# Final phase: issue order of the attention-output loads on the sync queue, and when GpSimd adds the first residual half

A Trainium2 kernel in raw Bass, reviewed for correctness before it was run.

## The reference

~~~python
import math
import jax, jax.numpy as jnp
from jax import lax
import numpy as np
D_MODEL = 1024
BATCH = 1
SEQ = 1024
DEPTH = 1
DEC_BATCH = 1
DEC_SEQ = 512
PAST_LEN = 128
PLE_DIM = 256
ATTN_WIDTH = D_MODEL // 2
LRU_WIDTH = D_MODEL - ATTN_WIDTH
N_HEADS = 8
HEAD_V = ATTN_WIDTH // N_HEADS
HEAD_QK = HEAD_V // 2
ATTN_SCALE = HEAD_QK ** -0.5
Q_BLOCK = 128
N_BUCKETS = 32
MAX_DIST = 128
LRU_BLOCKS = 8
LRU_BW = LRU_WIDTH // LRU_BLOCKS
LRU_C = 8.0
CONV_W = 4
CONV_LEFT = 2
IN_COLS = 4 * ATTN_WIDTH + 2 * LRU_WIDTH
EPS = 1e-6
kernel_name = "hybrid_diffattn_rglru_encoder"
def rms_norm(x, g):
    xf = x.astype(jnp.float32)
    y = xf * lax.rsqrt(jnp.mean(xf * xf, axis=-1, keepdims=True) + EPS)
    return (y * g.astype(jnp.float32)).astype(x.dtype)
def t5_bucket(rel):
    half = N_BUCKETS // 2
    max_exact = half // 2
    ret = jnp.where(rel > 0, half, 0)
    n = jnp.abs(rel)
    nf = jnp.maximum(n, 1).astype(jnp.float32)
    large = max_exact + (jnp.log(nf / max_exact) / math.log(MAX_DIST / max_exact)
                         * (half - max_exact)).astype(jnp.int32)
    large = jnp.minimum(large, half - 1)
    return ret + jnp.where(n < max_exact, n, large)
def diff_attention(q, k, v, q_norm, k_norm, lam, sub_norm, lam_init, rel_bias):
    B, S = q.shape[0], q.shape[1]
    qf = rms_norm(q, q_norm).astype(jnp.float32) * ATTN_SCALE
    kf = rms_norm(k, k_norm).astype(jnp.float32)
    vf = v.astype(jnp.float32)
    nb = S // Q_BLOCK
    qb = qf.reshape(B, nb, Q_BLOCK, N_HEADS, 2, HEAD_QK).transpose(1, 0, 2, 3, 4, 5)
    kpos = jnp.arange(S, dtype=jnp.int32)
    tbl = rel_bias.astype(jnp.float32)
    def one_block(args):
        qblk, j = args
        qpos = j * Q_BLOCK + jnp.arange(Q_BLOCK, dtype=jnp.int32)
        bias = tbl[t5_bucket(kpos[None, :] - qpos[:, None])]
        bias = jnp.transpose(bias, (2, 0, 1))
        s = jnp.einsum('bqhcd,bkhcd->bhcqk', qblk, kf) + bias[None, :, None]
        pr = jax.nn.softmax(s, axis=-1)
        w = pr[:, :, 0] - lam * pr[:, :, 1]
        return jnp.einsum('bhqk,bkhe->bqhe', w, vf)
    o = lax.map(one_block, (qb, jnp.arange(nb, dtype=jnp.int32)))
    o = o.transpose(1, 0, 2, 3, 4).reshape(B, S, N_HEADS, HEAD_V)
    o = rms_norm(o, sub_norm) * (1.0 - lam_init)
    return o.reshape(B, S, ATTN_WIDTH).astype(q.dtype)
def _lin_combine(c1, c2):
    a1, b1 = c1
    a2, b2 = c2
    return a1 * a2, a2 * b1 + b2
def rg_lru_branch(x, conv_w, conv_b, w_a, b_a, w_x, b_x, lru_lambda):
    B, S, W = x.shape
    xf = x.astype(jnp.float32)
    xp = jnp.pad(xf, ((0, 0), (CONV_LEFT, CONV_W - 1 - CONV_LEFT), (0, 0)))
    cw = conv_w.astype(jnp.float32)
    y = conv_b.astype(jnp.float32) + sum(xp[:, t:t + S] * cw[t] for t in range(CONV_W))
    yb = y.reshape(B, S, LRU_BLOCKS, LRU_BW)
    out = jnp.zeros_like(y)
    for d in range(2):
        r = jax.nn.sigmoid(jnp.einsum('bsni,nij->bsnj', yb, w_a[d].astype(jnp.float32)).reshape(B, S, W)
                           + b_a[d].astype(jnp.float32))
        i = jax.nn.sigmoid(jnp.einsum('bsni,nij->bsnj', yb, w_x[d].astype(jnp.float32)).reshape(B, S, W)
                           + b_x[d].astype(jnp.float32))
        log_a = -LRU_C * r * jax.nn.softplus(-lru_lambda[d].astype(jnp.float32))
        a = jnp.exp(log_a)
        bterm = jnp.sqrt(-jnp.expm1(2.0 * log_a)) * (i * y)
        _, hs = lax.associative_scan(_lin_combine, (a, bterm), reverse=(d == 1), axis=1)
        out = out + hs
    return out.astype(x.dtype)
def run_trunk(x, p, g_norm, w_in, q_norm, k_norm, lam_q1, lam_k1, lam_q2, lam_k2, sub_norm,
              rel_bias, conv_w, conv_b, w_a, b_a, w_x, b_x, lru_lambda, w_out, w_ple, w_pg, g_ple):
    B, S, _ = x.shape
    h = x
    for l in range(DEPTH):
        lam_init = 0.8 - 0.6 * math.exp(-0.3 * l)
        u = rms_norm(h, g_norm[l])
        z = jnp.einsum('bsd,dc->bsc', u, w_in[l])
        A = ATTN_WIDTH
        q = z[..., 0:A].reshape(B, S, N_HEADS, 2, HEAD_QK)
        k = z[..., A:2 * A].reshape(B, S, N_HEADS, 2, HEAD_QK)
        v = z[..., 2 * A:3 * A].reshape(B, S, N_HEADS, HEAD_V)
        g_att = z[..., 3 * A:4 * A]
        xr = z[..., 4 * A:4 * A + LRU_WIDTH]
        g_lru = z[..., 4 * A + LRU_WIDTH:]
        lam = (jnp.exp(jnp.sum(lam_q1[l].astype(jnp.float32) * lam_k1[l].astype(jnp.float32)))
               - jnp.exp(jnp.sum(lam_q2[l].astype(jnp.float32) * lam_k2[l].astype(jnp.float32)))
               + lam_init)
        o_att = diff_attention(q, k, v, q_norm[l], k_norm[l], lam, sub_norm[l], lam_init, rel_bias)
        o_lru = rg_lru_branch(xr, conv_w[l], conv_b[l], w_a[l], b_a[l], w_x[l], b_x[l], lru_lambda[l])
        mix = jnp.concatenate([o_att * jax.nn.silu(g_att), o_lru * jax.nn.silu(g_lru)], axis=-1)
        h = h + jnp.einsum('bsc,cd->bsd', mix, w_out[l])
        e = jnp.einsum('bsp,pd->bsd', p[l], w_ple[l]) * jax.nn.sigmoid(
            jnp.einsum('bsd,de->bse', h, w_pg[l]))
        h = h + rms_norm(e, g_ple[l])
    return h
def setup_inputs(seed: int = 0) -> dict:
    key = jax.random.key(seed)
    ks = jax.random.split(key, 32)
    f32 = jnp.float32
    nrm = lambda k, s, sc: jax.random.normal(k, s, f32) * sc
    a0 = jax.random.uniform(ks[20], (DEPTH, 2, LRU_WIDTH), f32, 0.9, 0.999)
    s0 = a0 ** (1.0 / LRU_C)
    lru_lambda = jnp.log(s0) - jnp.log1p(-s0)
    return {
        "x_prompt": nrm(ks[0], (BATCH, SEQ, D_MODEL), 1.0),
        "x_sample": nrm(ks[1], (DEC_BATCH, DEC_SEQ, D_MODEL), 1.0),
        "p_prompt": nrm(ks[2], (DEPTH, BATCH, SEQ, PLE_DIM), 1.0),
        "p_sample": nrm(ks[3], (DEPTH, DEC_BATCH, DEC_SEQ, PLE_DIM), 1.0),
        "g_norm": 1.0 + nrm(ks[4], (DEPTH, D_MODEL), 0.02),
        "w_in": nrm(ks[5], (DEPTH, D_MODEL, IN_COLS), D_MODEL ** -0.5),
        "q_norm": 1.0 + nrm(ks[6], (DEPTH, HEAD_QK), 0.02),
        "k_norm": 1.0 + nrm(ks[7], (DEPTH, HEAD_QK), 0.02),
        "lam_q1": nrm(ks[8], (DEPTH, HEAD_QK), 0.1),
        "lam_k1": nrm(ks[9], (DEPTH, HEAD_QK), 0.1),
        "lam_q2": nrm(ks[10], (DEPTH, HEAD_QK), 0.1),
        "lam_k2": nrm(ks[11], (DEPTH, HEAD_QK), 0.1),
        "sub_norm": 1.0 + nrm(ks[12], (DEPTH, HEAD_V), 0.02),
        "rel_bias": nrm(ks[13], (N_BUCKETS, N_HEADS), 0.5),
        "conv_w": nrm(ks[14], (DEPTH, CONV_W, LRU_WIDTH), CONV_W ** -0.5),
        "conv_b": nrm(ks[15], (DEPTH, LRU_WIDTH), 0.01),
        "w_a": nrm(ks[16], (DEPTH, 2, LRU_BLOCKS, LRU_BW, LRU_BW), LRU_BW ** -0.5),
        "b_a": nrm(ks[17], (DEPTH, 2, LRU_WIDTH), 0.1),
        "w_x": nrm(ks[18], (DEPTH, 2, LRU_BLOCKS, LRU_BW, LRU_BW), LRU_BW ** -0.5),
        "b_x": nrm(ks[19], (DEPTH, 2, LRU_WIDTH), 0.1),
        "lru_lambda": lru_lambda,
        "w_out": nrm(ks[21], (DEPTH, ATTN_WIDTH + LRU_WIDTH, D_MODEL), (ATTN_WIDTH + LRU_WIDTH) ** -0.5),
        "w_ple": nrm(ks[22], (DEPTH, PLE_DIM, D_MODEL), PLE_DIM ** -0.5),
        "w_pg": nrm(ks[23], (DEPTH, D_MODEL, D_MODEL), D_MODEL ** -0.5),
        "g_ple": 1.0 + nrm(ks[24], (DEPTH, D_MODEL), 0.02),
    }
def reference(x_prompt, x_sample, p_prompt, p_sample, g_norm, w_in, q_norm, k_norm,
              lam_q1, lam_k1, lam_q2, lam_k2, sub_norm, rel_bias, conv_w, conv_b,
              w_a, b_a, w_x, b_x, lru_lambda, w_out, w_ple, w_pg, g_ple):
    y_prompt = run_trunk(x_prompt, p_prompt, g_norm, w_in, q_norm, k_norm, lam_q1, lam_k1,
                         lam_q2, lam_k2, sub_norm, rel_bias, conv_w, conv_b, w_a, b_a, w_x,
                         b_x, lru_lambda, w_out, w_ple, w_pg, g_ple)
    y_sample = run_trunk(x_sample, p_sample, g_norm, w_in, q_norm, k_norm, lam_q1, lam_k1,
                         lam_q2, lam_k2, sub_norm, rel_bias, conv_w, conv_b, w_a, b_a, w_x,
                         b_x, lru_lambda, w_out, w_ple, w_pg, g_ple)
    return (y_prompt, y_sample)
_drawn_inputs = setup_inputs
def setup_inputs(seed=0):
    import zlib
    import numpy as np
    out = dict(_drawn_inputs(seed))
    spreads = {}
    factors = {'g_norm': 4.446,
     'q_norm': 8.0,
     'k_norm': 8.0,
     'lam_q1': 5.955,
     'lam_k1': 8.0,
     'lam_q2': 2.747,
     'lam_k2': 4.581,
     'sub_norm': 31.708,
     'b_a': 7.87,
     'b_x': 6.099,
     'g_ple': 34.016,
     'conv_b': 5.393}
    for name, (base, spread) in spreads.items():
        noise = np.random.default_rng([zlib.crc32(name.encode()), seed]).standard_normal(out[name].shape)
        drawn = base * np.exp(spread * noise) if base else spread * noise
        out[name] = __import__('jax').numpy.asarray(drawn.astype(out[name].dtype))
    for name, factor in factors.items():
        out[name] = (out[name] * factor).astype(out[name].dtype)
    return out
~~~

## The kernel before

This version passed the check below.

Parts that the change does not touch are left out, as marked.

~~~python
from contextlib import ExitStack
import numpy as np
import concourse.bass as bass
from concourse import mybir
F32 = mybir.dt.float32
F32R = mybir.dt.float32r
ALU = mybir.AluOpType
ACT = mybir.ActivationFunctionType
AX = mybir.AxisListType
ds = bass.ds
P = 128
D = 1024
KC = D // P
LONG, SHORT = 1024, 512
T = LONG + SHORT
NT = T // P
NB = T // 512
HEADS, HV, HQ = 8, 64, 32
A = HEADS * HV
W = D - A
LC = W // P
PLE = 256
PC = PLE // P
EPS = 1e-6
ATTN_SCALE = HQ ** -0.5
LAM_INIT = 0.8 - 0.6 * 1.0
LRU_C = 8.0
NBUCKET = 32
LINE = 2048
PAIRS = NT // 2
H1 = D // 2
XPAD = 2 + LONG + 1 + 2 + SHORT + 1
YLEN = XPAD - 3
GAP0, GAP1 = LONG, LONG + 3
YS = GAP1
# ... lines 36 to 45 left out
def encoder_layer(nc, x, x_t, p_in, g_norm, w_in, w_cols, norms, lams, rel_bias, onehot, chan, w_a, w_x,
                  w_out, w_ple, w_pg, g_ple, out):
    ctx = ExitStack()
    def sem(name):
        return ctx.enter_context(nc.semaphore(name))
    def dram(name, shape, dt):
        return nc.dram_tensor(name, shape, dt, kind="Internal").ap()
# ... lines 53 to 60 left out
    with ctx:
        def sb(name, shape, dt=F32, at=ctx):
            return at.enter_context(nc.sbuf_tensor(name, shape, dt))
        def psum(name, shape, dt=F32, at=ctx):
            return at.enter_context(nc.psum_tensor(name, shape, dt))
# ... lines 66 to 139 left out
        Y = sb("Y", [P, YLEN], F32, ph1b)
        R_ = sb("R_", [P, YLEN], F32, ph1b)
        I_ = sb("I_", [P, YLEN], F32, ph1b)
        A_ = sb("A_", [P, YLEN], F32, ph1b)
        TH = sb("TH", [P, YLEN], F32, ph1b)
# ... lines 145 to 148 left out
        HF = sb("HF", [P, YLEN], F32, ph1b)
        G_ = sb("G_", [P, YLEN], F32, ph1b)
        gate_w = sb("gate_w", [P, 2, 2, 64], F32, ph1b)
        I2_ = sb("I2_", [P, YLEN], F32, ph1b)
        XP = sb("XP", [P, XPAD], F32, ph1b)
# ... lines 154 to 170 left out
        WIDE = LONG - 1 + LONG - P + 1
        phase2 = ExitStack()
        E = sb("E_", [P, 5, 2, LONG], F32, phase2)
        WT = sb("WT", [P, 4, LONG // P, P], F32, phase2)
# ... lines 175 to 182 left out
        QL = [sb("QL0", [P, 2, LONG], F32R, phase2)]
        KL = [sb("KL0", [P, 2, LONG], F32R, phase2)]
# ... lines 185 to 195 left out
        E_SLOT = (3, 1, 0, 4, 2)
# ... lines 197 to 204 left out
        KB = 1024
        WEIGHTS_A, MIX_IN, E_REGION, V_REGION, O_REGION, RAW, LRU_W = 2496, 37600, 50144, 115680, 132064, 163808, 196576
# ... lines 207 to 229 left out
        m_hi = [put("m_hi0", O_REGION + 24 * KB, [P, LC, P], F32R), put("m_hi1", 35264, [P, LC, P], F32R)]
        m_lo = [put(f"m_lo{s}", O_REGION + (26 + 2 * s) * KB, [P, LC, P], F32R) for s in range(2)]
        sg = [put(f"sg{r}", WEIGHTS_A + 4 * KB * r, [P, D]) for r in range(2)]
        e_sb = put("e_sb", WEIGHTS_A + 8 * KB, [P, 2, D])
# ... lines 234 to 253 left out
        TOP, BOTTOM, LEFT, RIGHT = slice(0, LC), slice(LC, KC), slice(0, H1), slice(H1, D)
# ... lines 255 to 317 left out
        SEQ = [0, 1, 2, 8, 9, 3, 10, 4, 11, 5, 6, 7]
        WHOLE = [SEQ.index(t) for t in range(8, NT)]
        HALF = [i for i in range(NT) if i not in WHOLE]
        IN_DRAM = NT - 4
        fin = {k: sem(f"f_{k}") for k in (
            "o_in0", "o_in1", "o_sq", "o_red", "o_ms", "o_inv", "o_rs", "o_norm", "o_tr",
            "g_in", "mixed", "m_hi", "m_lo", "hp_in0", "hp_in1", "x_in0", "x_in1", "x_sum", "h_mm", "h_done",
            "h_out0", "h_out1", "w_hi", "w_sum", "w_lo", "p_hi", "p_lo",
            "t_act", "t_dve", "s_hi", "s_lo", "sig",
            "e_mm", "esq", "t_done", "y_half", "y_out0", "y_out1")}
        SECOND = {"h_in0": ("hp_in0", 16 * 4),
                  "h_in1": ("hp_in1", 16 * 4), "ems": ("o_ms", NT), "ers": ("o_rs", NT), "h_tr": ("o_tr", NT),
                  "g_mm": ("h_mm", NT), "cp": ("m_hi", NT), "c_add": ("h_done", NT), "s_sum": ("mixed", NT),
                  "y_done": ("x_sum", len(HALF)), "e_done": ("m_lo", NT)}
        START = {name: value for name, (_, value) in SECOND.items()}
        fin.update({name: fin[first] for name, (first, _) in SECOND.items()})
# ... lines 334 to 342 left out
        EARLY, LEAD = 7, 4
# ... lines 344 to 363 left out
        IN_STEPS = 16
# ... lines 365 to 370 left out
        ORDER = [PAIRS - 2, PAIRS - 1] + list(range(PAIRS - 2))
        LAST = PAIRS - 1
# ... lines 373 to 395 left out
        ZB = [(0, 0), (1, 0), (2, 0), (0, 1), (1, 1), (0, 2), (2, 1), (1, 2), (2, 2)]
        ZB += [(m, b) for m in range(3, 3 * LC) for b in range(NB)]
        LASTM = 3 * (LC - 1) + 1
        XR = (0, 3, 5, 8)
        LATE = (2, 1, 0)
# ... lines 401 to 406 left out
        STAGED = staged(len(ZB)) // NB
# ... lines 408 to 419 left out
        UNITS_C = 6
        ROWS = [slice(0, 64), slice(64, 128)]
# ... lines 422 to 433 left out
        SOFT_STEPS = 25
        def line_bank(b):
            return uT_ps[0:HEADS, b, :] if b < NB else qT_ps[0:HEADS, 0, :, :].rearrange("p a b -> p (a b)")
        UNITS = {0: (SHORT, 0), 1: (LONG, SHORT)}
        TOK0 = SHORT
        BLOCKS = [(h, u) for h in range(HEADS) for u in range(2)]
        STEPS = [(2 * h + u, h, u, qt) for h, u in BLOCKS for qt in range(UNITS[u][0] // P)]
        FIRST = [STEPS.index((2 * h + u, h, u, 0)) for h, u in BLOCKS]
        NSTEP = len(STEPS)
        @block.sync
        def _(sp):
# ... lines 445 to 602 left out
                        sp.wait_ge(qh_out[s], 32 + 32 * 12)
                    sp.wait_ge(lru_out, 64 * LC)
                    sp.wait_ge(line_out, 16)
                    load_bias(0)
                    load_stack(0, 0)
                if t == 4:
                    load_stack(1, 0)
                if t == 5:
                    load_wl(0)
                    load_wl(1)
                if t == 6:
                    load_wl(2)
                    load_wl(3)
                if t == 7:
                    load_stack(0, 1)
                sp.wait_ge(v_evac, 2 + t + 1)
                sp.dma_start(v_tok[t * P:(t + 1) * P, :], sq_junk[:, t % 2, :]).then_inc(v_out[t % 2], 16)
            def store_o(u, i):
                n_tok, first = UNITS[u]
                sp.wait_ge(o_done, 4 * i + 3 + u)
                sp.dma_start(o_tok[first:first + n_tok, ds(P * i, P)].rearrange("(t p) c -> p t c", p=P),
                             O_at[i % 2][:, first // P:(first + n_tok) // P, :]).then_inc(o_st[i % 2], 16)
            def load_v_first(u):
                n_tok, first = UNITS[u]
                sp.dma_start(V_at[0][:, first // P:(first + n_tok) // P, :],
                             v_tok[first:first + n_tok, 0:P].rearrange("(t p) c -> p t c", p=P)
                             ).then_inc(v_in[0] if u else first_in, 16)
            def load_v(i):
                sp.dma_start(V_at[i % 2][:], v_tok[:, ds(P * i, P)].rearrange("(t p) c -> p t c", p=P)
                             ).then_inc(v_in[i % 2], 16)
            def load_wa(k):
                if k >= 2:
                    sp.wait_ge(wo_hi_done, LC + k - 1)
                sp.dma_start(wa_raw[:, k, :], w_out[k * P:(k + 1) * P, :]).then_inc(wo_in[1 + k % 2], 16)
            def load_mf(t):
                if t >= 2:
                    sp.wait_ge(f_mm, 2 * (t - 1))
                for part in range(2):
                    sp.dma_start(mf[t % 2][:, part, :, :].bitcast(F32),
                                 mix_t[part, :, t * P:(t + 1) * P].rearrange("(k p) t -> p k t", p=P)
                                 ).then_inc(mf_in[t % 2], 16)
            def store_hp(j):
                sp.wait_ge(hp_done, j + 1)
                sp.dma_start(hpart[j // 2 * P:(j // 2 + 1) * P, j % 2 * 512:(j % 2 + 1) * 512], hp[:, j % 2, :]
                             ).then_inc(hp_out[j % 2], 16)
                if j % 2 and j // 2 + 2 < NT:
                    load_mf(j // 2 + 2)
            def load_wg(half):
                for k in range(4 * half, 4 * half + 4):
                    sp.dma_start(wg_raw[:, k, :], w_pg[k * P:(k + 1) * P, :]).then_inc(wg_in[half], 16)
            sp.wait_ge(qkv_mm, 3 * NT)
            for s in range(2):
                sp.wait_ge(v_out[s], 16 + 16 * 2)
            load_v_first(0)
            load_bias(1)
            load_mf(0)
            for s in range(2):
                sp.wait_ge(v_out[s], 16 + 16 * 6)
            load_v_first(1)
            for b in range(NB):
                sp.wait_ge(z_out[b], 16 * STAGED)
            sp.wait_ge(wT_done, 4)
            load_stack(1, 1)
            load_mf(1)
            for n in range(NSTEP - 8):
                blk, head, u, qt = STEPS[n]
                if n and half_out_at(n - 1):
                    store_hp(halves_out(n) - 1)
                if u == 0 and qt == 0 and head + 2 < HEADS:
                    sp.wait_ge(s_mm, 2 * (n + 4))
                    load_stack(0, head + 2)
                if u == 0 and qt == 3 and head and head % 2 == 0:
                    store_o(1, head // 2 - 1)
                    if head // 2 + 1 < HEADS // 2:
                        sp.wait_ge(o_mm, 6 * head)
                        load_v(head // 2 + 1)
                if u and qt == 2 and head in (1, 2, 3, 4):
                    load_wa(head - 1)
                if u and qt == 4 and head + 2 < HEADS:
                    sp.wait_ge(s_mm, 2 * (n + 4))
                    load_stack(1, head + 2)
                    sp.wait_ge(sb_done, 2 * (n + 4))
                    load_bias(head + 2)
                    if head == 0:
                        load_v(1)
                if u and qt == 4 and head == HEADS - 2:
                    sp.wait_ge(s_mm, 2 * (n + 4))
                    load_wg(0)
                if u and qt == 3 and head % 2 and head + 1 < HEADS:
                    store_o(0, head // 2)
            def load_o(n):
                if n >= 2:
                    sp.wait_ge(fin["o_norm"], n - 1)
                t = SEQ[n]
                sp.dma_start(o_in[n % 2][:], o_tok[t * P:(t + 1) * P, :]).then_inc(fin[f"o_in{n % 2}"], 16)
            def load_mix(n):
                if n:
                    sp.wait_ge(fin["mixed"], n)
                t = SEQ[n]
                sp.dma_start(Gt[:], z_ch[P:, t * P:(t + 1) * P].rearrange("(c r p) t -> p c r t", r=3, p=P)[:, :, 2, :]
                             ).then_inc(fin["g_in"], 16)
            def load_hp(k):
                t = SEQ[HALF[k]]
                if k >= 2:
                    sp.wait_ge(fin["h_done"], HALF[k - 2] + 1)
                for b in range(2):
                    sp.wait_ge(hp_out[b], 16 * t + 16)
                sp.dma_start(hp_sb[:, k % 2, :], hpart[t * P:(t + 1) * P, :]).then_inc(fin[f"hp_in{k % 2}"], 16)
            def load_x_again(n):
                t = SEQ[n]
                if n >= 2:
                    if n - 2 in HALF:
                        sp.wait_ge(fin["x_sum"], HALF.index(n - 2) + 1)
                    else:
                        sp.wait_ge(fin["h_done"], n - 1)
                sp.dma_start(x_rd[n % 2][:], x[t * P:(t + 1) * P, :]).then_inc(fin[f"x_in{n % 2}"], 16)
            def store_h(n):
                t = SEQ[n]
                sp.wait_ge(fin["h_done"], n + 1)
                sp.dma_start(h_tok[t * P:(t + 1) * P, :], h_sb[:, n % 4, :]).then_inc(fin[f"h_out{n % 2}"], 16)
            def load_h(g, r):
                t, slot = tile_of(g, r), slot_of(g, r)
                sp.wait_ge(fin["y_done"], START["y_done"] + 2 * (g - 2) + 2 - r)
                sp.wait_ge(fin[f"h_out{place_of(g, r) % 2}"], 16 * 4)
                sp.dma_start(h_sb[:, slot, :], h_tok[t * P:(t + 1) * P, :]).then_inc(fin[f"h_in{r}"], 16)
            def load_p(g, r):
                t = tile_of(g, r)
                if g:
                    sp.wait_ge(fin["p_lo"], 2 * g - r)
                sp.dma_start(p_sb[:, r, :, :], p_in[:, t * P:(t + 1) * P].rearrange("(k p) t -> p k t", p=P)
                             ).then_inc(fin[f"p_in{r}"], 16)
            def store_y(g, r):
                t = tile_of(g, r)
                if g < LAST:
                    sp.wait_ge(fin["y_done"], START["y_done"] + 2 * g + 2 - r)
                    sp.dma_start(out[t * P:(t + 1) * P, :], e_sb[:, r, :]).then_inc(fin[f"y_out{r}"], 16)
                else:
                    for b, c in enumerate((RIGHT, LEFT)):
                        sp.wait_ge(fin["y_half"], 2 * (1 - r) + b + 1)
                        sp.dma_start(out[t * P:(t + 1) * P, c], e_sb[:, r, c]).then_inc(fin[f"y_out{r}"], 16)
            sp.wait_ge(o_mm, 36)
            sp.wait_ge(o_st[0], 16 * 4)
            sp.wait_ge(sb_done, 2 * 84)
            sp.wait_ge(s_mm, 2 * 88)
            load_mix(0)
            load_x_again(0)
            store_hp(IN_STEPS - 3)
            store_o(0, HEADS // 2 - 1)
            sp.wait_ge(o_st[1], 16 * 3)
            load_o(0)
            load_o(1)
            load_hp(0)
            load_hp(1)
            store_hp(IN_STEPS - 2)
            load_mix(1)
            load_o(2)
            store_hp(IN_STEPS - 1)
            store_o(1, HEADS // 2 - 1)
            for b in range(2):
                sp.wait_ge(hp_out[b], 16 * IN_STEPS // 2)
            load_x_again(1)
            sp.wait_ge(o_st[1], 16 * 4)
            load_o(3)
            load_mf(10)
            load_mix(2)
            for n in range(NT):
                if 1 <= n < NT - 3:
                    load_o(n + 3)
                if n == 0:
                    sp.wait_ge(s_mm, 2 * NSTEP)
                    load_wg(1)
                if 1 <= n < NT - 2:
                    load_mix(n + 2)
                if 1 <= n < NT - 1:
                    load_x_again(n + 1)
                    if n + 1 in HALF and HALF.index(n + 1) >= 2:
                        load_hp(HALF.index(n + 1))
                if 1 <= n <= IN_DRAM:
                    store_h(n - 1)
                if n == 4:
                    load_mf(11)
                if n == 8:
                    sp.wait_ge(f_mm, 2 * NT)
                    for k in range(PC):
                        sp.dma_start(wp_raw[:, k, :], w_ple[k * P:(k + 1) * P, :]).then_inc(wp_in, 16)
                if n == 9:
                    load_p(0, 1)
                    load_p(0, 0)
            sp.dma_start(gpB[:], bass.AP(tensor=g_ple.tensor, offset=0, ap=[[0, P], [1, D]])).then_inc(gain_in, 16)
            for g in range(PAIRS):
                if g < LAST:
                    load_p(g + 1, 1)
                    load_p(g + 1, 0)
                for r in (1, 0):
                    store_y(g, r)
                    if g + 2 < PAIRS:
                        load_h(g + 2, r)
            for s in range(2):
                sp.wait_ge(fin[f"y_out{s}"], 16 * (PAIRS + 1))
        @block.gpsimd
        def _(gp):
            gp.memset(ident[:], 0.0).then_inc(ident_done, 1)
            gp.memset(neghalf[:], -0.5).then_inc(ident_done, 1)
            gp.wait_ge(ident_done, 2)
            gp.affine_select(out=ident[:], in_=ident[:], compare_op=ALU.not_equal, fill=1.0, base=0,
                             pattern=[[-1, P]], channel_multiplier=1).then_inc(ident_done, 1)
            def rsqrt(n, ss, ms, rs, width, mean, ready, ms_done, rs_done, credits=0):
                gp.wait_ge(ready, credits + n + 1)
                gp.tensor_scalar(ms, ss, 1.0 / mean, EPS, ALU.mult, ALU.add).then_inc(ms_done, 1)
                gp.wait_ge(ms_done, n + 1)
                gp.tensor_tensor(rs, ms, neghalf[:, 0:width], ALU.pow).then_inc(rs_done, 1)
            def q_scale(n):
                t = n % NT
                gp.wait_ge(q_red, n + 1)
                if n == 0:
                    gp.wait_ge(x_rs, 3 * NB)
                gp.tensor_scalar(msq[:, n % 2, :], ssq[:, n % 2, :], 1.0 / HQ, epsx[:, t:t + 1], ALU.mult, ALU.add
                                 ).then_inc(q_ms, 1)
                gp.wait_ge(q_ms, n + 1)
                gp.tensor_tensor(rsq[:, n % 2, :], msq[:, n % 2, :], neghalf[:], ALU.pow).then_inc(q_rs, 1)
            def x_scale(b):
                n = slice(4 * b, 4 * b + 4)
                gp.wait_ge(x_sq, 4 * b + 4)
                gp.tensor_scalar(msx[:, n], ssx[:, n], 1.0 / D, EPS, ALU.mult, ALU.add).then_inc(x_rs, 1)
                gp.wait_ge(x_rs, 3 * b + 1)
                gp.tensor_tensor(rsx[:, n], msx[:, n], neghalf[:, 0:4], ALU.pow).then_inc(x_rs, 1)
                gp.tensor_scalar(epsx[:, n], msx[:, n], EPS, None, ALU.mult).then_inc(x_rs, 1)
            def wA_low(m):
                gp.wait_ge(wAhi_done, m + 3)
                gp.tensor_tensor(wA_lo[:, m % 3, :, :], wA_raw[:, m % 3, :, :], wA_high_at(m).bitcast(F32),
                                 ALU.subtract).then_inc(wAlo_done, 1)
            def gated_input(c, e):
                gp.wait_ge(sig_done, units_to(c, e))
                gp.wait_ge(y_done, c + 1)
                gp.tensor_tensor(gated[e][:], gated[e][:], Y[:], ALU.mult).then_inc(iy_done, 1)
            def wB_low(g, pieces):
                for j in pieces:
                    gp.wait_ge(wBhi_done, 4 * g + j + 1)
                    gp.tensor_tensor(wB_lo[g][:, 2 * j:2 * j + 2, :], wB_raw[g][:, 2 * j:2 * j + 2, :],
                                     wB_hi[g][:, 2 * j:2 * j + 2, :].bitcast(F32), ALU.subtract
                                     ).then_inc(wBlo_done[0], 1)
            for b in range(NB):
                x_scale(b)
            steps = [0]
            def step(ins):
                steps[0] += 1
                ins.then_inc(soft_step, 1)
                gp.wait_ge(soft_step, steps[0])
            spv = [sp_w[:, j, :].rearrange("p (a b) -> p a b", b=2) for j in range(4)]
            gp.wait_ge(lam_exp, 2)
            step(gp.tensor_scalar(spv[2], spv[1], 2.0, None, ALU.add))
            step(gp.tensor_tensor(spv[0], spv[2], neghalf[:, 0:2 * LC].rearrange("p (a b) -> p a b", b=2), ALU.pow))
            step(gp.tensor_tensor(spv[3], spv[0], spv[0], ALU.mult))
            step(gp.tensor_tensor(spv[0], spv[1], spv[3], ALU.mult))
            step(gp.tensor_tensor(spv[1], spv[0], spv[0], ALU.mult))
            step(gp.tensor_scalar(spv[2], spv[1], 1.0 / 17, 1.0 / 15, ALU.mult, ALU.add))
            wA_low(3)
            for odd in (13, 11, 9, 7, 5, 3, 1):
                step(gp.tensor_tensor(spv[3], spv[2], spv[1], ALU.mult))
                step(gp.tensor_scalar(spv[2], spv[3], 1.0 / odd, None, ALU.add))
            step(gp.tensor_tensor(spv[3], spv[2], spv[0], ALU.mult))
            step(gp.tensor_tensor(spv[2], spv[3], spv[3], ALU.add))
            step(gp.tensor_tensor(spv[0], spv[2], nrate[:], ALU.add))
            gp.tensor_scalar(rate[:], spv[0], LRU_C, None, ALU.mult).then_inc(soft_step, 1)
            gp.tensor_scalar(nrate[:], spv[0], -LRU_C, None, ALU.mult).then_inc(soft_step, 1)
            def lru_low(c):
                gp.wait_ge(lruhi_done, c + 1)
                gp.tensor_tensor(lru_lo[:], G_[:], lru_hi[:].bitcast(F32), ALU.subtract).then_inc(lrulo_done, 1)
            for c in range(LC - 1):
                wA_low(3 * c + 4)
                if c:
                    lru_low(c - 1)
                gated_input(c, 0)
                if c == LC - 2:
                    gp.wait_ge(scan_done, 2 * c + 1)
                    wB_low(0, (0, 1))
                if LATE[c] == 2:
                    wA_low(3 * c + 5)
                gated_input(c, 1)
                if LATE[c] < 2:
                    wA_low(3 * c + 5)
                if c < LC - 2:
                    wA_low(3 * c + 6)
                if c == LC - 2:
                    wB_low(0, (2, 3))
            lru_low(LC - 2)
            gated_input(LC - 1, 0)
            for n in range(2 * NT):
                g, t = n // NT, n % NT
                if n == 6:
                    gated_input(LC - 1, 1)
                if n == NT:
                    lru_low(LC - 1)
                q_scale(n)
            def combine(n):
                n_tok = UNITS[STEPS[n][2]][0]
                one, two = (weights_at(n)[:, c, split_at(n):n_tok] for c in range(2))
                gp.wait_ge(w_dve, n + 1)
                gp.tensor_tensor(two, two, ratio[:, n % 4:n % 4 + 1].to_broadcast([P, n_tok - split_at(n)]),
                                 ALU.mult).then_inc(scaled, 1)
                gp.wait_ge(scaled, n + 1)
                gp.tensor_tensor(one, one, two, ALU.add).then_inc(w_gp, 1)
            def wa_low(k, b):
                c = slice(512 * b, 512 * b + 512)
                gp.wait_ge(wo_hi_done, LC + k + 1)
                low = gp.tensor_tensor(wa_lo[:, k, c], wa_raw[:, k, c], wa_hi[:, k, c].bitcast(F32), ALU.subtract)
                if b:
                    low.then_inc(wa_lo_done, 1)
            for n in range(NSTEP):
                blk, head, u, qt = STEPS[n]
                combine(n)
                if u == 0 and qt < 2 and head in (2, 3, 4, 5):
                    wa_low(head - 2, qt)
            def o_scale(n):
                gp.wait_ge(fin["o_red"], n + 1)
                gp.tensor_scalar(mso[:, n % 2, :], sso[:, n % 2, :], 1.0 / HV, EPS, ALU.mult, ALU.add
                                 ).then_inc(fin["o_ms"], 1)
                gp.wait_ge(fin["o_ms"], n + 1)
                gp.tensor_tensor(rso[:, n % 2, :], mso[:, n % 2, :], neghalf[:, 0:HEADS], ALU.pow
                                 ).then_inc(fin["o_rs"], 1)
            def add_half(k):
                n = HALF[k]
                gp.wait_ge(fin[f"x_in{n % 2}"], 16 * (n // 2) + 16)
                gp.wait_ge(fin[f"hp_in{k % 2}"], 16 * (k // 2) + 16)
                gp.tensor_tensor(hp_sb[:, k % 2, :], hp_sb[:, k % 2, :], x_rd[n % 2][:], ALU.add
                                 ).then_inc(fin["x_sum"], 1)
            def embedding_low(k):
                gp.wait_ge(wp_hi_done, k + 1)
                gp.tensor_tensor(wp_lo[:, k, :], wp_raw[:, k, :], wp_hi[:, k, :].bitcast(F32),
                                 ALU.subtract).then_inc(wp_lo_done, 1)
            o_scale(0)
            add_half(0)
            o_scale(1)
            for k in range(1, len(HALF) - 1):
                add_half(k)
            embedding_low(0)
            embedding_low(1)
            def sum_low(g, i, raw, pair):
                gp.wait_ge(fin["s_hi"], 4 * g + i)
                gp.tensor_tensor(pair[1][:], raw[:], pair[0][:].bitcast(F32), ALU.subtract).then_inc(fin["s_lo"], 1)
            def sums_low(g):
                sum_low(g, 1, s3_raw, s3)
                sum_low(g, 2, s1_raw, s1)
                sum_low(g, 3, s2_raw, s2)
            def p_low(g, r):
                gp.wait_ge(fin["p_hi"], 2 * g + 2 - r)
                gp.tensor_tensor(p_lo[:, r, :, :], p_sb[:, r, :, :], p_hi[:, r, :, :].bitcast(F32), ALU.subtract
                                 ).then_inc(fin["p_lo"], 1)
            def e_scale(g, r):
                k = 2 * g + 2 - r
                gp.wait_ge(fin["esq"], k)
                gp.tensor_scalar(mse[:, r:r + 1], sse[:, r:r + 1], 1.0 / D, EPS, ALU.mult, ALU.add
                                 ).then_inc(fin["ems"], 1)
                gp.wait_ge(fin["ems"], START["ems"] + k)
                gp.tensor_tensor(rse[:, r:r + 1], mse[:, r:r + 1], neghalf[:, 0:1], ALU.pow).then_inc(fin["ers"], 1)
            def add_h(g, r):
                gp.wait_ge(fin["t_done"], 2 * g + 2 - r)
                gp.tensor_tensor(e_sb[:, r, :], e_sb[:, r, :], h_sb[:, slot_of(g, r), :], ALU.add
                                 ).then_inc(fin["y_done"], 1)
            sums_low(0)
            add_half(len(HALF) - 1)
            gp.wait_ge(fin["x_sum"], len(HALF))
            p_low(0, 1)
            p_low(0, 0)
            sum_low(0, 4, s4_raw, s4)
            for g in range(LAST):
                if g:
                    e_scale(g - 1, 0)
                    add_h(g - 1, 0)
                sums_low(g + 1)
                e_scale(g, 1)
                sum_low(g + 1, 4, s4_raw, s4)
                p_low(g + 1, 1)
                p_low(g + 1, 0)
                add_h(g, 1)
            e_scale(LAST - 1, 0)
            add_h(LAST - 1, 0)
            for r in (1, 0):
                gp.wait_ge(fin["ems"], START["ems"] + 2 * LAST + 2 - r)
                gp.tensor_tensor(rse[:, r:r + 1], mse[:, r:r + 1], neghalf[:, 0:1], ALU.pow).then_inc(fin["ers"], 1)
        @block.scalar
        def _(act):
            act.dma_start(g_col[:], g_norm).then_inc(gain_in, 16)
            act.sem_inc(v_evac, 2)
            def square_x(n):
                act.wait_ge(x_in[n % 4], 16 * (n // 4) + 16)
                if n:
                    act.wait_ge(x_sq, n)
                act.activation(x_junk[:], x_sb[:, n % 4, :], ACT.Square, accum_out=ssx[:, n:n + 1]
                               ).then_inc(x_sq, 1)
            def u_high(b, k):
                act.wait_ge(xT_in[xT_group_of(b, k)], 16 * b + 16)
                act.activation(u_hi[:, b, k, :], u_raw[:, b, k, :], ACT.Copy, scale=g_col[:, k:k + 1]
                               ).then_inc(uhi_done, 1)
            def wA_high_slice(k, ready):
                act.wait_ge(ready, 16)
                act.activation(wA_hi[:, :, k, :], wA_raw[:, 0:2, k, :], ACT.Copy)
                act.activation(wA_high_at(2)[:, k, :], wA_raw[:, 2, k, :], ACT.Copy).then_inc(wAhi_done, 1)
            def wA_high(m):
                k = slice(2 if m < 3 else 0, KC)
                act.wait_ge(wA_in[m % 3], 16 * (m // 3) + 16)
                if m >= 4:
                    act.wait_ge(z_mm, wA_high_free(m))
                act.activation(wA_high_at(m)[:, k, :], wA_raw[:, m % 3, k, :], ACT.Copy).then_inc(wAhi_done, 1)
            def line_up(b):
                act.wait_ge(line_ps, NB + b + 1)
                act.activation(line_st[:, b * 512:(b + 1) * 512], line_bank(b), ACT.Copy).then_inc(line_sb, 1)
            def sig(g):
                c, e, b = unit_at(g)
                u = 2 * c + e
                recurrence, update = unit_banks(g)
                act.wait_ge(gate_mm, g + 1)
                if b == 0:
                    act.wait_ge(lru_clear, 1)
                    if u:
                        act.wait_ge(m_done, u)
                    if c:
                        act.wait_ge(scan_done, u - 1)
                act.activation(R_[:, unit_columns(b)], recurrence, ACT.Sigmoid, bias=chan_sb[:, c, 5 + e:6 + e])
                act.activation(gated[e][:, unit_columns(b)], update, ACT.Sigmoid, bias=chan_sb[:, c, 7 + e:8 + e]
                               ).then_inc(sig_done, 1)
            def z_sigmoid(i):
                if ZB[i][0] in XR:
                    return
                n = staged(i)
                act.wait_ge(z_evac, i + 1)
                act.wait_ge(z_fin, n)
                act.activation(z_gate(), z_stage[:, n % NB, :], ACT.Sigmoid).then_inc(z_sig, 1)
            def decays(c, e):
                u = 2 * c + e
                act.wait_ge(sig_done, units_to(c, e))
                if u == 0:
                    act.wait_ge(soft_step, SOFT_STEPS)
                if u:
                    act.wait_ge(scan_done, u)
                else:
                    act.wait_ge(line_out, 16)
                act.activation(A_[:], R_[:], ACT.Exp, scale=nrate[:, c, e:e + 1]).then_inc(a_done, 1)
                if c and e == 0:
                    act.wait_ge(sum_done, c)
                act.activation(TH[:], R_[:], ACT.Tanh, scale=rate[:, c, e:e + 1]).then_inc(th_done, 1)
                act.wait_ge(a_done, u + 1)
                act.wait_ge(th_done, u + 1)
                act.activation(R_[:], A_[:], ACT.Square).then_inc(asq_done, 1)
            def root(c, e):
                act.wait_ge(m_done, 2 * c + e + 1)
                act.activation(TH[:], TH[:], ACT.Sqrt).then_inc(sqrt_done, 1)
            def wB_high(g, pieces):
                act.wait_ge(wB_in[g], 64)
                if g == 0:
                    act.wait_ge(z_mm, z_blocks_to(3))
                for j in pieces:
                    act.activation(wB_hi[g][:, 2 * j:2 * j + 2, :], wB_raw[g][:, 2 * j:2 * j + 2, :], ACT.Copy
                                   ).then_inc(wBhi_done, 1)
            act.wait_ge(ident_done, 2)
            act.activation(ssx[:, NT:NT + 1], neghalf[:, 0:1], ACT.Copy)
            act.wait_ge(gain_in, 16)
            u_high(0, 0)
            wA_high_slice(0, wA_first_in)
            u_high(0, 1)
            wA_high_slice(1, first_in)
            wA_high(0)
            u_high(0, 2)
            u_high(0, 3)
            wA_high(1)
            for k in range(4, KC):
                u_high(0, k)
            wA_high(2)
            for n in range(4):
                square_x(n)
            act.wait_ge(uhi_done, KC + 2)
            for k in range(2, KC):
                u_high(1, k)
            for n in range(4, 8):
                square_x(n)
            for k in range(KC):
                u_high(2, k)
            for n in range(8, NT):
                square_x(n)
            z_sigmoid(1)
            z_sigmoid(2)
            z_sigmoid(4)
            act.wait_ge(lam_dot, 2)
            act.activation(lam_w[:, 2, 0:2], lam_w[:, 1, 0:2], ACT.Exp).then_inc(lam_exp, 1)
            act.activation(sp_w[:, 1, :], sp_w[:, 0, :], ACT.Exp, scale=-1.0).then_inc(lam_exp, 1)
            wA_high(3)
            for b in range(4):
# ... lines 1090 to 1409 left out
        def _(dve):
# ... lines 1411 to 1716 left out
            def o_gate(n):
                dve.wait_ge(fin["o_tr"], n + 1)
                dve.wait_ge(fin["g_in"], 16 * n + 16)
                if n:
                    dve.wait_ge(fin["m_lo"], n)
                dve.scalar_tensor_tensor(out=mr[:].rearrange("p a b -> p (a b)"),
                                         in0=t_ps[:, n % 2, :, :].rearrange("p a b -> p (a b)"),
                                         scalar=gains[:, 2:3], in1=Gt[:].rearrange("p a b -> p (a b)"),
                                         op0=ALU.mult, op1=ALU.mult).then_inc(fin["mixed"], 1)
            def mix_low(n):
                dve.wait_ge(fin["m_hi"], n + 1)
                dve.tensor_tensor(m_lo[n % 2][:], mr[:], m_hi[n % 2][:].bitcast(F32), ALU.subtract
                                  ).then_inc(fin["m_lo"], 1)
            def add_x(n):
                dve.wait_ge(fin["h_mm"], n + 1)
# ... lines 1732 to 1911 left out
        def _(pe):
# ... lines 1913 to 2158 left out
            def mix_product(n, between=None):
# ... lines 2160 to 2164 left out
                if n in WHOLE[1:]:
                    half_tile(2 * SEQ[n])
                    half_tile(2 * SEQ[n] + 1)
                    turn_o(n + 1)
                pe.wait_ge(fin["m_lo"], n + 1)
                for b in range(2):
                    c = slice(b * 512, (b + 1) * 512)
                    mm = product(mix_bank(n)[:, b, :], [(m_hi[n % 2][:, k, :], m_lo[n % 2][:, k, :], wa_hi[:, k, c],
                                                         wa_lo[:, k, c]) for k in range(LC)], start=n in HALF)
                    if between and b == 0:
# ... lines 2175 to 2307 left out
def kernel(**inputs):
# ... lines 2309 to 2311 left out
    per_part = np.stack([np.tile(g["q_norm"][0], P // HQ), np.tile(g["k_norm"][0], P // HQ),
                         np.tile(g["sub_norm"][0], P // HV), np.tile(g["sub_norm"][0], P // HV)], axis=1)
# ... lines 2314 to 2341 left out
    for name, a in arrays_in.items():
        a = np.ascontiguousarray(a)
        feed["in_" + name] = a
        args.append(nc.dram_tensor("in_" + name, a.shape, mybir.dt.from_np(a.dtype), kind="ExternalInput").ap())
    out = nc.dram_tensor("out_y", (T, D), F32, kind="ExternalOutput").ap()
# ... lines 2347 to 2350 left out
~~~

## The change

The change retunes the start of the output-projection phase. The load of the fifth attention tile moves ahead of the per-tile loop, so its transfer is queued before the second half of `w_pg` and the other loads. GpSimd holds back its first residual addition until the first two mixed tiles have been split into high and low parts, which keeps that addition away from the vector engine's critical start. The arithmetic and the total number of loads stay the same.

~~~diff
--- before.py
+++ after.py
@@ -764,10 +764,11 @@
             sp.wait_ge(o_st[1], 16 * 4)
             load_o(3)
             load_mf(10)
             load_mix(2)
+            load_o(4)
             for n in range(NT):
-                if 1 <= n < NT - 3:
+                if 2 <= n < NT - 3:
                     load_o(n + 3)
                 if n == 0:
                     sp.wait_ge(s_mm, 2 * NSTEP)
                     load_wg(1)
@@ -920,8 +921,10 @@
                 gp.wait_ge(fin["o_ms"], n + 1)
                 gp.tensor_tensor(rso[:, n % 2, :], mso[:, n % 2, :], neghalf[:, 0:HEADS], ALU.pow
                                  ).then_inc(fin["o_rs"], 1)
             def add_half(k):
+                if k == 0:
+                    gp.wait_ge(fin["m_lo"], 2)
                 n = HALF[k]
                 gp.wait_ge(fin[f"x_in{n % 2}"], 16 * (n // 2) + 16)
                 gp.wait_ge(fin[f"hp_in{k % 2}"], 16 * (k // 2) + 16)
                 gp.tensor_tensor(hp_sb[:, k % 2, :], hp_sb[:, k % 2, :], x_rd[n % 2][:], ALU.add
~~~

## The check

The check is the build for the chip, then a run in the instruction-level simulator with its race detector on. The run must end, and the outputs must be finite and agree with the reference within bounds. The ways it can end:

A. it passes
B. a data race: two accesses to the same memory (SBUF, PSUM or DRAM) that nothing orders, a PSUM bank conflict among them
C. a semaphore race: a wait that different increments can meet, or an increment or clear that is not ordered with a wait and can change what the wait sees
D. deadlock or hang: instructions wait on each other for ever, whether the build finds the cycle, the simulator stops, or the run times out
E. NaN or inf turns up in an output or on the way
F. wrong values: finite, but they differ from the reference by more than the check allows
G. a read of memory that was never written or still holds another tile's data, or an access out of bounds
H. the build refuses the kernel: no space, an operand or instruction that the hardware rules do not allow, or a check of the builder such as low-precision accumulation
I. the chip stops the program with an error

## The review, before the run

**Load counts on the sync queue.** Before, the prologue issued `load_o(0..3)` and the loop issued `load_o(n + 3)` for n = 1..8, which is tiles 4..11. Now the prologue also issues `load_o(4)`, and `if 2 <= n < NT - 3` gives tiles 5..11. Both versions make twelve loads, six per `o_in` semaphore, in the same order. This is safe.

**Reuse of `o_in[0]`.** `load_o(4)` still waits for `o_norm >= 3`, so tile 2 has been consumed before its slot is overwritten. Its source is `SEQ[4] = 9`, which lies in unit 1. The sync queue has already passed `sp.wait_ge(o_st[1], 16 * 4)`. This is safe.

**Sync queue order.** `load_o(4)` now stands before `load_wg(1)` instead of after it. Tile 2's normalisation needs `load_o(2)`, which was issued earlier. The preceding `load_mix(2)` already waits for `mixed >= 2` without `load_wg(1)`. `load_mix(3)`, `load_x_again(2)` and `load_hp(2)` came after `load_o(4)` before as well. A new cycle here is unlikely, though the vector and scalar code for tile 2 is partly left out.

**The new GpSimd wait.** `add_half(0)` begins with `gp.wait_ge(fin["m_lo"], 2)`. The semaphore starts at zero, and the shown increment is one per tile at the end of `mix_low(n)`. The second use, `e_done`, starts from NT = 12. Because `mix_low(n)` waits for `m_hi >= n + 1`, and `o_gate(n)` waits for `m_lo >= n`, the value 2 means that `mix_low(1)` has finished.

Working back from that value for tile 1:
- `mix_low(1)` subtracts from `mr`, which `o_gate(1)` writes, and waits for `m_hi >= 2`.
- `o_gate(1)` waits for `o_tr >= 2`, the transpose of the normalised tile 1.
- The per-token scale `rso` keeps tokens on the partitions, so it is applied before that transpose; afterwards tokens lie along the free dimension. So `o_norm` for tile 1 needs `rso[:, 1, :]`, published by the second `o_rs` increment.
- That value is written by `o_scale(1)` on GpSimd, through `gp.tensor_tensor(rso[:, n % 2, :], ...).then_inc(fin["o_rs"], 1)`.

The GpSimd stream reads `o_scale(0)`, `add_half(0)`, `o_scale(1)`. GpSimd blocks inside `add_half(0)`, and the instruction that lets `m_lo` go from 1 to 2 is behind it on the same queue. Semaphore waits are taken in program order on an engine, so nothing can overtake. `m_lo` can reach 1 through tile 0, which used `o_scale(0)`, and then stays there.

The other engines stop behind this. `mixed` stays at 1, so the sync queue waits in `load_mix(2)` for 2 and never reaches the moved load. `x_sum` stays at 0, so tile 0's residual sum cannot complete either.

**Could another engine supply `o_rs = 2`?** Only `o_scale(0)` and `o_scale(1)` are called on GpSimd, while the second-use base `START["ers"] = NT` implies twelve increments. Tiles 2..11 must therefore be scaled in omitted code. A duplicate scale of tile 1 there would write the same `rso` slot and upset the NT base, so it is implausible.

**A wait for 1 would be different.** That value needs only tile 0, so it would not close this particular cycle, although the omitted vector order would still matter.

**Races and values.** `hp_sb` and `x_rd` for the first half keep their `x_in` and `hp_in` waits, and an extra wait adds no unordered access. No shape, dtype, PSUM bank or arithmetic changes. No newly ordered access runs before the stall.

**Least trust.** `gp.wait_ge(fin["m_lo"], 2)` in `add_half`, called one line before `o_scale(1)`.

Chances: A 3%, B 1%, C 1%, D 93%, E 0.5%, F 0.5%, G 0.5%, H 0.5%, I 0%.

Forecast: D

## The result

The version deadlocked.

~~~text
DeadlockException: Deadlock detected!
simulate(): machine quiescent with 38 timeline(s) still parked — deadlock:
  core 0 I-10627: parked on DeviceAcquire { device: Engine { engine: PE, component: WAIT_STAGE }, role: OTHER, parts: DeviceParts { mask: 65535, mode: 0 } }
  core 0 I-10627: parked on SemWait { wait: SyncWait { sync_type: semaphore, id: 225, ant_name: Some("f_o_norm"), wait_mode: sem_ge_imm, wait_value: Some(2), wait_reg: None }, receive_overhead_ns: 29 }
  core 0 I-10628: parked on DeviceAcquire { device: Engine { engine: PE, component: WAIT_STAGE }, role: OTHER, parts: DeviceParts { mask: 65535, mode: 0 } }
  core 0 I-10629: parked on DeviceAcquire { device: Engine { engine: PE, component: WAIT_STAGE }, role: OTHER, parts: DeviceParts { mask: 65535, mode: 0 } }
  core 0 I-10630: parked on DeviceAcquire { device: Engine { engine: PE, component: WAIT_STAGE }, role: OTHER, parts: DeviceParts { mask: 65535, mode: 0 } }
  core 0 I-10631: parked on DeviceAcquire { device: Engine { engine: PE, component: WAIT_STAGE }, role: OTHER, parts: DeviceParts { mask: 65535, mode: 0 } }
  core 0 I-10632: parked on DeviceAcquire { device: Engine { engine: PE, component: WAIT_STAGE }, role: OTHER, parts: DeviceParts { mask: 65535, mode: 0 } }
  core 0 I-10633: parked on DeviceAcquire { device: Engine { engine: PE, component: WAIT_STAGE }, role: OTHER, parts: DeviceParts { mask: 65535, mode: 0 } }
  core 0 I-10634: parked on DeviceAcquire { device: Engine { engine: PE, component: WAIT_STAGE }, role: OTHER, parts: DeviceParts { mask: 65535, mode: 0 } }
  core 0 I-1538:
~~~

## The repair

A later version passed the same check. Against the failing version:

~~~diff
--- before.py
+++ after.py
@@ -916,19 +916,19 @@
                     wa_low(head - 2, qt)
             def o_scale(n):
                 gp.wait_ge(fin["o_red"], n + 1)
                 gp.tensor_scalar(mso[:, n % 2, :], sso[:, n % 2, :], 1.0 / HV, EPS, ALU.mult, ALU.add
                                  ).then_inc(fin["o_ms"], 1)
                 gp.wait_ge(fin["o_ms"], n + 1)
                 gp.tensor_tensor(rso[:, n % 2, :], mso[:, n % 2, :], neghalf[:, 0:HEADS], ALU.pow
                                  ).then_inc(fin["o_rs"], 1)
             def add_half(k):
-                if k == 0:
+                if k == 1:
                     gp.wait_ge(fin["m_lo"], 2)
                 n = HALF[k]
                 gp.wait_ge(fin[f"x_in{n % 2}"], 16 * (n // 2) + 16)
                 gp.wait_ge(fin[f"hp_in{k % 2}"], 16 * (k // 2) + 16)
                 gp.tensor_tensor(hp_sb[:, k % 2, :], hp_sb[:, k % 2, :], x_rd[n % 2][:], ALU.add
                                  ).then_inc(fin["x_sum"], 1)
             def embedding_low(k):
                 gp.wait_ge(wp_hi_done, k + 1)
                 gp.tensor_tensor(wp_lo[:, k, :], wp_raw[:, k, :], wp_hi[:, k, :].bitcast(F32),
~~~

## Why

**The fault.** The line that causes the deadlock is `gp.wait_ge(fin["m_lo"], 2)` under `if k == 0:` in `add_half`. GpSimd issues its calls here in this order: `o_scale(0)`, `add_half(0)`, `o_scale(1)`, then the loop over `add_half(k)` from 1. The waiter is therefore inside the second call, and `o_scale(1)` is the third call on the same in-order queue.

The wait needs two increments of `m_lo`. `mix_low(n)` posts one per tile.

- `mix_low(1)` subtracts from `mr`, which `o_gate(1)` writes.
- `o_gate(1)` begins with `dve.wait_ge(fin["o_tr"], n + 1)`, so it needs `o_tr` at 2, one increment per tile.
- The tool message shows a PE instruction, I-10627, parked on `f_o_norm` with `wait_value: Some(2)`. That fits the transpose of tile 1 waiting for its normalised input. The PE body is omitted, so the fit is an inference from the semaphore name and the value.
- The second `o_norm` needs the scale `rso[:, 1, :]`. `o_scale(1)` writes it and posts the second `o_rs`. The code that reads `rso` is omitted, so its wait on `o_rs` is inferred.

The cycle is:

1. GpSimd waits in `add_half(0)` for `m_lo` to reach 2.
2. `m_lo` waits, through `mixed` and `o_tr`, for `o_norm` to reach 2.
3. `o_norm` waits for `o_rs` to reach 2.
4. `o_rs` waits for `o_scale(1)`, which stands behind the GpSimd wait.

`o_scale(0)` had already been issued, so tile 0's scale was not held up by this wait. The other engines then run dry behind the cycle. On the sync queue, `load_o(3)` waits for `o_norm >= n - 1`, which is 2, so that queue cannot pass this line. The relocated `load_o(4)` stands further on and is never reached. The seven PE lines for I-10628 to I-10634 show instructions parked on the same PE wait stage as I-10627; they read as a consequence and not a cause.

**The repair.** Its one changed line turns `if k == 0:` into `if k == 1:`. `add_half(1)` is the first trip of the loop, which stands after `o_scale(1)`. GpSimd now issues `add_half(0)` and `o_scale(1)` without this wait, so `o_rs` can reach 2. `o_norm`, `o_tr`, `mixed` and `m_lo` can follow, and the wait is met.

This is a cure and not a silencing, because the wait remains but no longer stands in front of its own producer. The passing run also shows that nothing needed for `m_lo` to reach 2 depends on `add_half(1)` or on anything behind it on GpSimd.

**What has nothing to do with it.** The early `load_o(4)` and the guard `if 2 <= n < NT - 3` are unchanged by the repair, and the version with them passed. They therefore did not cause the hang.

**What is not settled.** The printed tool text breaks off at I-1538, so no GpSimd entry for the `m_lo` wait is visible. Whether a wait for 1 at `k == 0` would run is also open (not run).

## On a chip

Yes, it would hang: the cycle comes from the code's own semaphore waits and program order, and is not a rule of the checker alone. The Trainium skill's page "Debugging Trainium Hangs" lists an unsatisfiable set of semaphore waits as a cause of kernel hangs, and its "PSUM — Partial Sum Buffer" page calls GpSimd's queue strict FIFO, so `o_scale(1)` could not overtake the wait. No chip run is shown.

## The review in hindsight

The review was right. The deciding step was working back from the value 2 to `o_scale(1)` and comparing that with the GpSimd order "`o_scale(0)`, `add_half(0)`, `o_scale(1)`". It also asked whether another engine could supply the second `o_rs`, and rejected that by the count of twelve from `START["ers"] = NT`. The PE instruction parked on `f_o_norm` at 2 agrees with the chain.

One detail is wrong: "the sync queue waits in `load_mix(2)` for 2". On that queue `load_o(3)` comes earlier and carries `sp.wait_ge(fin["o_norm"], n - 1)`, which is 2, and `o_norm` never gets there. The sync queue cannot pass that line, so it never reaches `load_mix(2)`. The conclusion that the moved load is never reached still holds.

## What to carry to other kernels

When a new wait is added inside a helper, find every call of that helper and list what stands after it on the same engine's queue. Then trace the awaited value back to its producers, with the numbers: a wait for 2 on a per-tile semaphore needs the work of tile 1 that leads up to its increment. If a link that the value cannot do without is issued later on the waiting engine, the kernel deadlocks, as `add_half(0)` did ahead of `o_scale(1)`; here, moving the wait past that call was enough.
